# Two-layer transformer trunk with mixed attention and mixture-of-experts

A Trainium2 kernel in Tile, and a series of changes to it. Each change is traced through the code, then its result is given.

The kernel runs two layers over 256 tokens of width 1024: an attention layer (`even` or `odd`), a normalisation, a mixture of 16 experts taken in eight pairs, and a gated per-layer step `ple`. Weights stream as 8 KiB-per-partition chunks in `PLAN` order from `fetch` into the `NBUF` slots of `wp`, and `take` hands each chunk to its reader. Activations live in five reused slots of `big`, matmul results in four "w" and four "acc" banks of PSUM, and many short-lived tiles in pools opened per layer. At p = 2 of the expert loop a runtime `tc.If` block, `overflow`, handles tokens beyond the capacity of 64. The scheduler derives the waits between conflicting accesses from the tiles' reads and writes, and a slot passes to the next tile of its tag once all accesses of the former are done.

## The inputs

The reference program's inputs, by name, type and shape:

~~~text
x: float32 [1, 256, 1024]
p: float32 [2, 1, 256, 256]
rel_bias: float32 [32, 4]
router_w: float32 [1024, 16]
even_w_in: float32 [1, 1024, 3072]
even_w_out: float32 [1, 1024, 1024]
even_lambda: float32 [1, 4, 64]
even_diff_norm: float32 [1, 128]
even_ret_norm: float32 [1, 128]
odd_w_in: float32 [1, 1024, 3088]
odd_b_forget: float32 [1, 16]
odd_w_out: float32 [1, 1024, 1024]
ln_mix_g: float32 [2, 1024]
ln_mix_b: float32 [2, 1024]
ln_ffn_g: float32 [2, 1024]
ln_ffn_b: float32 [2, 1024]
moe_w_gate: float32 [2, 16, 1024, 512]
moe_w_up: float32 [2, 16, 1024, 512]
moe_w_down: float32 [2, 16, 512, 1024]
ple_proj: float32 [2, 256, 1024]
ple_gate: float32 [2, 1024, 1024]
~~~

## The kernel

This version passes the check below. Parts that the changes do not touch are left out, as marked.

~~~python
import math
from contextlib import ExitStack
import numpy as np
import concourse.bass as bass
import concourse.tile as tile
from concourse import mybir
from concourse._compat import with_exitstack
F32 = mybir.dt.float32
FR = mybir.dt.float32r
BF = mybir.dt.bfloat16
I32 = mybir.dt.int32
U32 = mybir.dt.uint32
AF = mybir.ActivationFunctionType
OP = mybir.AluOpType
AX = mybir.AxisListType
D = 1024
S = 256
FF = 512
NE = 16
CAP = 64
ALPHA = 4.0 ** 0.25
EPS = 1e-5
LAM_INIT = 0.8 - 0.6 * math.exp(-0.3 * 0)
NEG = -1e30
DEPTH = 2
def moe_steps(l):
    out = []
    for p in range(8):
        out.append([(n, l, e, kh) for n in ("g", "u") for kh in range(2) for e in (2 * p, 2 * p + 1)])
        if p:
            out.append([("d", l, e, fh) for fh in range(2) for e in (2 * p - 2, 2 * p - 1)])
        if p == 6:
            out.append([("pp", l)])
    out.append([("d", l, e, fh) for fh in range(2) for e in (14, 15)])
    return [c for s in out for c in s]
# ... lines 36 to 42 left out
            def qk(g):
                return [("oqk", g, kh) for kh in range(2)]
            def v(h):
                return [("ov", h, kh) for kh in range(2)]
# ... lines 47 to 51 left out
PLAN = plan()
AT = {k: i for i, k in enumerate(PLAN)}
NCHUNK = len(PLAN)
def piece(inp, key):
    n = key[0]
    def kn(w, k0, c0, nk=4, nc=512):
        return w[k0 * 128:(k0 + nk) * 128, c0:c0 + nc].reshape(nk, 128, nc).transpose(1, 0, 2)
# ... lines 59 to 78 left out
def t5_buckets():
    d = np.maximum(np.arange(256), 1).astype(np.float32)
    large = 16 + (np.log(d / np.float32(16)) / np.float32(math.log(8)) * np.float32(16)).astype(np.int32)
    large = np.minimum(large, 31)
    dist = np.arange(256)
    return np.where(dist < 16, dist, large)
# ... lines 85 to 117 left out
P_MG, P_MB, P_FG, P_FB, P_DG, P_RG, P_RW, P_WF, P_END = 0, 16, 32, 48, 64, 65, 66, 194, 322
def params(inp):
    p = np.zeros((128, P_END), np.float32)
    def col(a):
        return a.reshape(2, 8, 128).transpose(2, 0, 1).reshape(128, 16)
# ... lines 123 to 132 left out
def trunk(ctx: ExitStack, tc, w, xT_d, pT_d, prm_d, rows_d, rb_d, cst_d, e_d, dt_d, out):
    nc = tc.nc
    PE, ACT, DVE, POOL = nc.tensor, nc.scalar, nc.vector, nc.gpsimd
    const = ctx.enter_context(tc.tile_pool(name="const", bufs=1))
    big = ctx.enter_context(tc.tile_pool(name="big", bufs=1))
    wp = ctx.enter_context(tc.tile_pool(name="wp", bufs=NBUF))
    wsp = ctx.enter_context(tc.tile_pool(name="wsp", bufs=NSPL))
    small = ctx.enter_context(tc.tile_pool(name="small", bufs=2))
    psum = ctx.enter_context(tc.tile_pool(name="psum", bufs=4, space=bass.MemoryType.PSUM))
    dram = ctx.enter_context(tc.tile_pool(name="dram", bufs=1, space=bass.MemoryType.DRAM))
    def bank(tag, dt=F32):
        return psum.tile([128, 512], dt, name=tag, tag=tag)
    ahead = {}
    pos = [0]
    def fetch(n=1):
        for _ in range(n):
            i = pos[0]
            if i >= NCHUNK:
                return
            t = wp.tile([128, 2048], F32, name="wt", tag="wt")
            nc.sync.dma_start(out=t, in_=w[i])
            ahead[PLAN[i]] = t
            pos[0] += 1
    def take(*key, n=512):
        while key not in ahead:
            fetch()
        return ahead.pop(key).rearrange("p (k n) -> p k n", n=n)
    cst = const.tile([128, C_END], F32, name="cst")
    prm = const.tile([128, P_END], F32, name="prm")
    def slot(i, name, dt=F32, shape=(128, 8, S)):
        return big.tile(list(shape), dt, name=name, tag=f"s{i}")
    x0 = slot(4, "x0")
    for k in range(4):
        nc.sync.dma_start(out=x0[:, 2 * k:2 * k + 2, :], in_=xT_d[:, 2 * k:2 * k + 2, :])
        if k == 0:
            fetch(1)
    nc.scalar.dma_start(out=cst, in_=cst_d)
    nc.scalar.dma_start(out=prm, in_=prm_d)
    ident = cst[:, C_ID:C_ID + 128]
    trione = cst[:, C_TRI:C_TRI + 256]
    ones = cst[:, C_ONE:C_ONE + 128]
    strict = cst[:, C_STR:C_STR + 128]
    slots = cst[:, C_SL:C_SL + 64]
    i16 = cst[:, C_I16:C_I16 + 16]
    w4 = cst[:, C_W4:C_W4 + 4]
    aident = cst[:, C_AI:C_AI + 128]
    rw = prm[:, P_RW:P_RW + 128].rearrange("p (k e) -> p k e", k=8)
    wf = prm[:, P_WF:P_WF + 128].rearrange("p (k e) -> p k e", k=8)
    identr = const.tile([128, 128], FR, name="identr")
    DVE.tensor_copy(identr, ident)
    mhalf = const.tile([128, 8], F32, name="mhalf")
    POOL.memset(mhalf, -0.5)
    def rsqrt(out_, in_):
        POOL.tensor_tensor(out_, in_, mhalf[:, 0:in_.shape[-1]], op=OP.pow)
    def split(hi, lo, src):
        ACT.activation(hi, src, AF.Copy)
        DVE.tensor_tensor(lo, src, hi, op=OP.subtract)
    def wsplit(wt, j, n=512):
        src = wt.rearrange("p k n -> p (k n)")[:, j * 1024:(j + 1) * 1024]
        hi = wsp.tile([128, 1024], FR, name="whi", tag="whi")
        lo = wsp.tile([128, 1024], FR, name="wlo", tag="wlo")
        split(hi, lo, src)
        return [t.rearrange("p (k n) -> p k n", n=n) for t in (hi, lo)]
    def mm3(o, wa, wb, start, stop):
        for i, (p, q) in enumerate(((0, 0), (1, 0), (0, 1))):
            PE.matmul(o, lhsT=wa[p], rhs=wb[q], start=start and i == 0, stop=stop and i == 2, skip_group_check=True)
    def proj_T(banks, wts, x2, nblk):
        for u in range(4):
            w2 = wsplit(wts[u // 2], u % 2)
            for kk in range(2):
                k = 2 * u + kk
                for b in range(nblk):
                    o = banks[b // 2].rearrange("p (b t) -> p b t", b=2)[:, b % 2, :]
                    mm3(o, [t[:, kk, b * 128:(b + 1) * 128] for t in w2], [t[:, k, :] for t in x2],
                        k == 0 and b % 2 == 0, k == 7)
    def proj_tok(banks, wts, x2):
        for u in range(4):
            w2 = wsplit(wts[u // 2], u % 2)
            for kk in range(2):
                k = 2 * u + kk
                for tt in range(2):
                    mm3(banks[tt], [t[:, k, tt * 128:(tt + 1) * 128] for t in x2], [t[:, kk, :] for t in w2],
                        k == 0, k == 7)
    def norm_stats(banks2, name):
        st = small.tile([128, 2, 6], F32, name=name + "st")
        for i in range(2):
            DVE.bn_stats(st[:, i, :], banks2[i])
        mv = small.tile([128, 2], F32, name=name + "mv")
        DVE.bn_aggr(mv, st)
        ve = small.tile([128, 1], F32, name=name + "ve")
        DVE.tensor_scalar(ve, mv[:, 1:2], EPS / ALPHA ** 2, None, op0=OP.add)
        rs = small.tile([128, 1], F32, name=name + "rs")
        rsqrt(rs, ve)
        return mv[:, 0:1], rs
    def layer_norm_T(acc, dst, g0, b0, tok, parts=None):
        for tt in range(2):
            mu, rs = norm_stats(acc[tt], "ln")
            for nh in range(2):
                DVE.tensor_scalar(tok[:, tt, nh * 512:(nh + 1) * 512], acc[tt][nh], mu, rs,
                                  op0=OP.subtract, op1=OP.mult)
        for kb in range(4):
            pt = bank("w").rearrange("p (b t) -> p b t", b=2)
            for b in range(2):
                for tt in range(2):
                    k = 2 * kb + b
                    PE.transpose(pt[:, b, tt * 128:(tt + 1) * 128], tok[:, tt, k * 128:(k + 1) * 128], ident)
            for b in range(2):
                k = 2 * kb + b
                ACT.activation(dst[:, k, :], pt[:, b, :], AF.Identity, bias=prm[:, b0 + k:b0 + k + 1],
                               scale=prm[:, g0 + k:g0 + k + 1])
                if parts:
                    DVE.tensor_copy(parts[0][:, k, :], dst[:, k, :])
                    DVE.tensor_tensor(parts[1][:, k, :], dst[:, k, :], parts[0][:, k, :], op=OP.subtract)
    def even(x2, y2, acc):
        with ExitStack() as es:
            one = es.enter_context(tc.tile_pool(name="ev1", bufs=1))
            two = es.enter_context(tc.tile_pool(name="ev2", bufs=2))
# ... lines 250 to 253 left out
            rb = one.tile([33, 4], F32, name="rb")
# ... lines 255 to 257 left out
            dt = one.tile([128, 4, 256], F32, name="dt")
            nc.scalar.dma_start(out=dt.rearrange("p h t -> p (h t)"), in_=dt_d)
            lsum = one.tile([128, 2], F32, name="lsum")
            lscr = one.tile([128, 64], F32, name="lscr")
# ... lines 262 to 265 left out
            lexp = one.tile([128, 2], F32, name="lexp")
            ACT.activation(lexp, lsum, AF.Exp)
            nlam = one.tile([128, 1], F32, name="nlam")
# ... lines 269 to 272 left out
            for dst, c0 in ((qaT, 0), (kaT, 512)):
# ... lines 274 to 279 left out
                if c0 == 0:
# ... lines 281 to 284 left out
                    scr = dram.tile([4, 384], F32, name="scr")
# ... lines 286 to 290 left out
            bias = one.tile([128, 4, 384], F32, name="bias")
# ... lines 292 to 299 left out
            def a_scores(h):
                t = two.tile([128, 2, 384], F32, name="t")
                for c in range(2):
                    s = bank("w")
                    r = slice(c * 64, c * 64 + 64)
                    PE.matmul(s[:, 0:256], lhsT=qaT[r, h, 128:256], rhs=kaT[r, h, :], start=True, stop=True)
                    PE.matmul(s[:, 256:384], lhsT=qaT[r, h, 0:128], rhs=kaT[r, h, 0:128], start=True, stop=True)
                    DVE.tensor_tensor(t[:, c, :], s[:, 0:384], bias[:, h, :], op=OP.add)
                nm = two.tile([128, 2, 2], F32, name="nm")
                DVE.tensor_reduce(nm[:, 1, :], t[:, :, 0:256], axis=AX.X, op=OP.max, negate=True)
                DVE.tensor_reduce(nm[:, 0, :], t[:, :, 256:384], axis=AX.X, op=OP.max, negate=True)
                rs = two.tile([128, 2, 2], F32, name="rs")
                for tt, c0, c1 in ((1, 0, 256), (0, 256, 384)):
                    for c in range(2):
                        ACT.activation(t[:, c, c0:c1], t[:, c, c0:c1], AF.Exp, bias=nm[:, tt, c:c + 1],
                                       accum_out=rs[:, tt, c:c + 1])
                ri = two.tile([128, 2, 2], F32, name="ri", bufs=4)
                DVE.reciprocal(ri, rs)
                co = two.tile([128, 2], F32, name="co")
                DVE.scalar_tensor_tensor(co, rs[:, :, 0], nlam, ri[:, :, 1], op0=OP.mult, op1=OP.mult)
                ap = t[:, 0, :]
                for tt, c0, c1 in ((1, 0, 256), (0, 256, 384)):
                    DVE.scalar_tensor_tensor(ap[:, c0:c1], t[:, 1, c0:c1], co[:, tt:tt + 1], t[:, 0, c0:c1],
                                             op0=OP.mult, op1=OP.add)
                pt = bank("w")
                PE.transpose(pt[:, 0:128], ap[:, 256:384], ident)
                PE.transpose(pt[:, 128:256], ap[:, 0:128], ident)
                PE.transpose(pt[:, 256:384], ap[:, 128:256], ident)
                aT = two.tile([128, 384], F32, name="aT", bufs=4)
                ACT.activation(aT, pt[:, 0:384], AF.Copy)
                apT[h] = (aT, ri)
            def tok(c0):
                wts = [take("ein", c0, kh) for kh in range(2)]
                bk = [bank("acc") for _ in range(2)]
                proj_tok(bk, wts, x2)
                return bk
            a_scores(0)
            qk = tok(1536)
            a_scores(1)
            rot = slot(3, "rot", shape=(128, 4, 512))
            for tt in range(2):
                q3 = qk[tt].rearrange("p (h d) -> p h d", d=64)
                ctb = cst[:, C_CT + 64 * tt:C_CT + 64 * tt + 64]
                stb = cst[:, C_ST + 64 * tt:C_ST + 64 * tt + 64]
                DVE.tensor_tensor(rot[:, tt, :].rearrange("p (h d) -> p h d", d=64), q3,
                                  ctb[:, None, :].to_broadcast([128, 8, 64]), op=OP.mult)
                sw = rot[:, 2 + tt, :].rearrange("p (h d) -> p h d", d=64)
                for i in range(2):
                    DVE.tensor_tensor(sw[:, :, 32 * i:32 * i + 32], q3[:, :, 32 - 32 * i:64 - 32 * i],
                                      stb[:, None, 32 * i:32 * i + 32].to_broadcast([128, 8, 32]), op=OP.mult)
                DVE.tensor_tensor(rot[:, tt, :], rot[:, tt, :], sw.rearrange("p h d -> p (h d)"), op=OP.add)
            va = tok(1024)
            va_sb = one.tile([128, 2, 512], F32, name="va_sb")
            for tt in range(2):
                ACT.activation(va_sb[:, tt, :], va[tt], AF.Copy)
            a_scores(2)
            qkT = one.tile([128, 4, 256], F32, name="qkT")
            for i in range(2):
                pt = bank("w").rearrange("p (b t) -> p b t", b=2)
                for b in range(2):
                    for tt in range(2):
                        c = (2 * i + b) * 128
                        PE.transpose(pt[:, b, tt * 128:(tt + 1) * 128], rot[:, tt, c:c + 128], ident)
                ACT.activation(qkT[:, 2 * i:2 * i + 2, :], pt, AF.Copy)
            a_scores(3)
            vb = tok(2048)
            vg = slot(4, "vg", shape=(128, 4, 512))
            vb_sb, sg = vg[:, 0:2, :], vg[:, 2:4, :]
            for tt in range(2):
                ACT.activation(vb_sb[:, tt, :], vb[tt], AF.Copy)
            sT = one.tile([128, 4, 384], F32, name="sT", tag="bias")
            for h in range(4):
                r = slice((h % 2) * 64, (h % 2) * 64 + 64)
                s = bank("w")
                PE.matmul(s[:, 0:256], lhsT=qkT[r, 2 + h // 2, 0:128], rhs=qkT[r, h // 2, :], start=True, stop=True)
                PE.matmul(s[:, 256:384], lhsT=qkT[r, 2 + h // 2, 128:256], rhs=qkT[r, h // 2, 128:256],
                          start=True, stop=True)
                DVE.tensor_tensor(sT[:, h, 0:256], s[:, 0:256], dt[:, h, :], op=OP.mult)
                DVE.tensor_tensor(sT[:, h, 256:384], s[:, 256:384], dt[:, h, 0:128], op=OP.mult)
            gb = tok(2560)
            for tt in range(2):
                ACT.activation(sg[:, tt, :], gb[tt], AF.Silu)
            def pv(src, v, tt, h, o):
                q = slice(h * 128, (h + 1) * 128)
                PE.matmul(o[:, q], lhsT=src[:, tt * 128:(tt + 1) * 128], rhs=v[:, 0, q], start=True, stop=tt == 0)
                if tt:
                    PE.matmul(o[:, q], lhsT=src[:, 256:384], rhs=v[:, 1, q], start=False, stop=True)
            yh, yl = slot(2, "yh", FR), slot(3, "yl", FR)
            y2.extend((yh, yl))
            gs = one.tile([128, 2], F32, name="gs")
            DVE.tensor_scalar(gs[:, 0:1], prm[:, P_DG:P_DG + 1], (1.0 - LAM_INIT) / ALPHA, None, op0=OP.mult)
            DVE.tensor_scalar(gs[:, 1:2], prm[:, P_RG:P_RG + 1], 1.0 / ALPHA, None, op0=OP.mult)
            def to_yT(src, k0, g, tt):
                pt = bank("w").rearrange("p (b t) -> p b t", b=4)
                for h in range(4):
                    PE.transpose(pt[:, h, :], src[:, h * 128:(h + 1) * 128], ident)
                c = slice(tt * 128, (tt + 1) * 128)
                ACT.activation(yh[:, k0:k0 + 4, c], pt, AF.Copy, scale=g)
                DVE.scalar_tensor_tensor(yl[:, k0:k0 + 4, c], pt, g, yh[:, k0:k0 + 4, c],
                                         op0=OP.mult, op1=OP.subtract)
            for tt in range(2):
                o = bank("w")
                for h in range(4):
                    pv(apT[h][0], va_sb, tt, h, o)
                ms = two.tile([128, 4], F32, name="ms")
                sq = two.tile([128, 128], F32, name="sq")
                for h in range(4):
                    ACT.activation(sq, o[:, h * 128:(h + 1) * 128], AF.Square, accum_out=ms[:, h:h + 1])
                ra = two.tile([128, 4], F32, name="ra")
                for h in range(4):
                    DVE.tensor_copy(ra[:, h:h + 1], apT[h][1][:, tt, 0:1])
                v = two.tile([128, 4], F32, name="v")
# ... lines 412 to 414 left out
                sc = two.tile([128, 4], F32, name="sc")
                rsqrt(sc, v)
                DVE.tensor_tensor(sc, sc, ra, op=OP.mult)
                y = two.tile([128, 512], F32, name="ya")
# ... lines 419 to 421 left out
            for tt in range(2):
# ... lines 423 to 425 left out
                st = two.tile([128, 4, 6], F32, name="bst")
                mv = two.tile([128, 4, 2], F32, name="bmv")
# ... lines 428 to 430 left out
                v = two.tile([128, 4], F32, name="bv")
                DVE.tensor_scalar(v, mv[:, :, 1], EPS, None, op0=OP.add)
                sc = two.tile([128, 4], F32, name="bsc")
                rsqrt(sc, v)
                y = two.tile([128, 512], F32, name="ya")
# ... lines 436 to 442 left out
    def out_proj(l, x2, y2, acc):
        for tt in range(2):
            acc.append([bank("acc") for _ in range(2)])
        for tt in range(2):
            for k in range(8):
                for i in range(2):
                    PE.matmul(acc[tt][k // 4][:, (k % 4) * 128:(k % 4 + 1) * 128],
                              lhsT=x2[i][:, k, tt * 128:(tt + 1) * 128], rhs=identr,
                              start=k % 4 == 0 and i == 0, stop=False, skip_group_check=True)
        for kh in range(2):
            for nh in range(2):
                wt = take("wo", l, kh, nh)
                for u in range(2):
                    w2 = wsplit(wt, u)
                    for tt in range(2):
                        for kk in range(2):
                            k = 4 * kh + 2 * u + kk
                            mm3(acc[tt][nh], [t[:, k, tt * 128:(tt + 1) * 128] for t in y2],
                                [t[:, kk, :] for t in w2], False, k == 7)
    def odd(x2, y2, acc):
        with ExitStack() as es:
            one = es.enter_context(tc.tile_pool(name="od1", bufs=1))
            two = es.enter_context(tc.tile_pool(name="od2", bufs=2))
            bf_row = one.tile([128, 16], F32, name="bf_row")
            nc.scalar.dma_start(out=bf_row, in_=bass.AP(tensor=rows_d.tensor, offset=rows_d.offset + 256,
                                                        ap=[[0, 128], [1, 16]]))
            identb = one.tile([128, 128], BF, name="identb")
            DVE.tensor_copy(identb, ident)
            negm = one.tile([128, 128], BF, name="negm")
            DVE.tensor_scalar(negm, strict, NEG, None, op0=OP.mult)
            sel = one.tile([96, 16], BF, name="sel")
# ... lines 474 to 481 left out
            z = one.tile([128, 2, 16], F32, name="z")
            DVE.tensor_tensor(z, zf[:, :, 0:16], bf_row[:, None, :].to_broadcast([128, 2, 16]), op=OP.add)
            az = one.tile([128, 2, 16], F32, name="az")
# ... lines 485 to 487 left out
            lf = one.tile([128, 2, 96], F32, name="lf")
            POOL.memset(lf, 0.0)
            for i in range(3):
                DVE.scalar_tensor_tensor(lf[:, :, 32 * i:32 * i + 16], z, 0.0, az, op0=OP.min, op1=OP.subtract)
            pc = bank("w")
            PE.matmul(pc[0:96, 0:256], lhsT=lf[:, 0, :], rhs=trione, start=True, stop=False, skip_group_check=True)
            PE.matmul(pc[0:96, 128:256], lhsT=lf[:, 1, :], rhs=trione[:, 0:128], start=False, stop=True,
                      skip_group_check=True)
            cum3 = one.tile([96, 256], BF, name="cum3")
            res = one.tile([96, 256], F32, name="res")
            part = one.tile([96, 256], BF, name="part")
# ... lines 499 to 508 left out
            def values(vh):
                wts = [take("ov", vh, kh) for kh in range(2)]
                bk = [bank("acc") for _ in range(2)]
                proj_tok(bk, wts, x2)
                v_sb[vh] = vv[:, 2 * vh:2 * vh + 2, :]
                for tt in range(2):
                    ACT.activation(v_sb[vh][:, tt, :], bk[tt], AF.Copy)
            def qk_proj(g):
                wts = [take("oqk", g, kh) for kh in range(2)]
                bk = [bank("acc") for _ in range(2)]
                proj_T(bk, wts, x2, 4)
                q = two.tile([128, 2, 256], F32, name="qT")
                k = two.tile([128, 2, 256], F32, name="kT")
                ACT.activation(q.rearrange("p b t -> p (b t)"), bk[0], AF.Copy, scale=0.125)
                ACT.activation(k.rearrange("p b t -> p (b t)"), bk[1], AF.Copy)
                return q, k
            def scores(g, b, q, k):
                sb = [bank("w") for _ in range(2)]
                for i in range(2):
                    r = slice(64 * i, 64 * i + 64)
                    PE.matmul(sb[i][:, 0:256], lhsT=q[r, b, 128:256], rhs=k[r, b, :], start=True, stop=False,
                              skip_group_check=True)
                    PE.matmul(sb[i][:, 256:384], lhsT=q[r, b, 0:128], rhs=k[r, b, 0:128], start=False, stop=False,
                              skip_group_check=True)
                ps = []
                for i in range(2):
                    h = 4 * g + 2 * b + i
                    s = sb[i]
                    PE.matmul(s[:, 0:256], lhsT=sel[:, h:h + 1].to_broadcast([96, 128]), rhs=cum3, start=False, stop=False, skip_group_check=True)
                    PE.matmul(s[:, 256:384], lhsT=sel[:, h:h + 1].to_broadcast([96, 128]), rhs=cum3[:, 0:128], start=False, stop=False,
                              skip_group_check=True)
                    PE.matmul(s[:, 128:256], lhsT=identb, rhs=negm, start=False, stop=True, skip_group_check=True)
                    PE.matmul(s[:, 256:384], lhsT=identb, rhs=negm, start=False, stop=True, skip_group_check=True)
                    nm = two.tile([128, 2], F32, name="nm", bufs=4)
                    DVE.tensor_reduce(nm[:, 1:2], s[:, 0:256], axis=AX.X, op=OP.max, negate=True)
                    DVE.tensor_reduce(nm[:, 0:1], s[:, 256:384], axis=AX.X, op=OP.max, negate=True)
                    p = two.tile([128, 384], F32, name="p", bufs=4)
                    rs = two.tile([128, 2], F32, name="rs", bufs=4)
# ... lines 547 to 549 left out
                    ri = two.tile([128, 2], F32, name="ri", bufs=4)
# ... lines 551 to 555 left out
                for i in range(2):
                    pt = bank("w")
                    p = ps[i]
                    PE.transpose(pt[:, 0:128], p[:, 256:384], ident)
                    PE.transpose(pt[:, 128:256], p[:, 0:128], ident)
                    PE.transpose(pt[:, 256:384], p[:, 128:256], ident)
                    t = two.tile([128, 384], F32, name="pT", bufs=4)
                    if i:
# ... lines 564 to 570 left out
                for i in range(2):
                    c = (blk % 4) * 128 + 64 * i
                    r = slice(64 * i, 64 * i + 64)
                    PE.matmul(o[r, 0:256], lhsT=v[:, 0, c:c + 64], rhs=pT[i][:, 0:256], start=True, stop=False,
                              skip_group_check=True)
                    PE.matmul(o[r, 128:256], lhsT=v[:, 1, c:c + 64], rhs=pT[i][:, 256:384], start=False, stop=True,
                              skip_group_check=True)
                ACT.activation(yh[:, blk, :], o[:, 0:256], AF.Copy, scale=1.0 / ALPHA)
# ... lines 579 to 595 left out
    def router(l, hT, keep):
# ... lines 597 to 601 left out
        T = small.tile
        def new(shape, name, dt=F32):
            return T([128] + shape, dt, name=name)
# ... lines 605 to 650 left out
        M = new([2, 16], "r_M")
# ... lines 652 to 654 left out
        PE.matmul(pv[:, 0, :], lhsT=strict, rhs=M[:, 0, :], start=True, stop=True)
        PE.matmul(pv[:, 1, :], lhsT=ones, rhs=M[:, 0, :], start=True, stop=False)
        PE.matmul(pv[:, 1, :], lhsT=strict, rhs=M[:, 1, :], start=False, stop=True)
        PE.matmul(pp[0:1, 32:48], lhsT=ones[:, 0:1], rhs=M[:, 0, :], start=True, stop=False)
        PE.matmul(pp[0:1, 32:48], lhsT=ones[:, 0:1], rhs=M[:, 1, :], start=False, stop=True)
        pos = keep.tile([128, 2, 16], F32, name="r_pos")
        DVE.scalar_tensor_tensor(pos, pv, 1.0, M, op0=OP.add, op1=OP.mult)
# ... lines 662 to 668 left out
        gate = keep.tile([128, 2, 16], F32, name="r_gate")
        DVE.tensor_tensor(gate, eq[:, :, 0, :], eq[:, :, 1, :], op=OP.add)
        fm = small.tile([1, 1], F32, name="r_fm")
        DVE.tensor_reduce(fm, pp[0:1, 32:48], axis=AX.X, op=OP.max)
        fi = keep.tile([1, 1], I32, name="r_fi")
        DVE.tensor_scalar(fi, fm, float(CAP), None, op0=OP.is_gt)
        return pos, gate, fi
    def moe(l, hT, n2, acc, keep, two, free):
            nh_, nl_ = n2
            pos, gate, fi = router(l, hT, keep)
            g0, b0 = P_MG + 8 * l, P_MB + 8 * l
            xg, aT, sT, gsl = {}, {}, {}, {}
            def gather(q):
                sel = two.tile([128, 2, 4 * CAP], FR, name="sel")
# ... lines 683 to 704 left out
                for b in range(2):
                    for tt in range(2):
                        c = slice(b * 128, (b + 1) * 128)
                        PE.transpose(o[:, b, tt * 128:(tt + 1) * 128], s32[:, tt, c], ident)
                        PE.matmul(og[:, 16 * b:16 * b + 16], lhsT=s32[:, tt, c], rhs=gate[:, tt, :],
                                  start=tt == 0, stop=tt == 1, skip_group_check=True)
                st = two.tile([128, 2, 256], FR, name="sT")
                DVE.tensor_copy(st, o)
                sT[q] = st
                gg = two.tile([128, 2], F32, name="gg")
# ... lines 715 to 718 left out
            def gate_up(p):
# ... lines 720 to 731 left out
                a = two.tile([128, FF], F32, name="a")
# ... lines 733 to 735 left out
                for f in range(4):
                    PE.transpose(pt[:, f * 128:(f + 1) * 128], a[:, f * 128:(f + 1) * 128], ident)
                t = two.tile([128, 4, 128], F32, name="aT")
                DVE.tensor_copy(t.rearrange("p f s -> p (f s)"), pt)
                aT[p] = t
            def down(p):
                ws = {}
# ... lines 743 to 746 left out
                for f in range(4):
                    for nh in range(2):
                        for i in range(2):
                            PE.matmul(ob[nh][64 * i:64 * i + 64, :], lhsT=aT[p][:, f, 64 * i:64 * i + 64],
                                      rhs=ws[i, f // 2][:, f % 2, nh * 512:(nh + 1) * 512],
                                      start=f == 0, stop=f == 3)
                y2 = [wsp.tile([128, D], FR, name=n, tag=n) for n in ("whi", "wlo")]
                gg = gsl[p // 2][:, p % 2:p % 2 + 1]
                for nh in range(2):
                    c = slice(nh * 512, (nh + 1) * 512)
                    ACT.activation(y2[0][:, c], ob[nh], AF.Copy, scale=gg)
                    DVE.scalar_tensor_tensor(y2[1][:, c], ob[nh], gg, y2[0][:, c], op0=OP.mult, op1=OP.subtract)
                for tt in range(2):
                    for nh in range(2):
                        for i in range(2):
                            PE.matmul(acc[tt][nh], lhsT=sT[p // 2][:, p % 2, tt * 128:(tt + 1) * 128],
                                      rhs=y2[i][:, nh * 512:(nh + 1) * 512], start=p == 0 and i == 0,
                                      stop=p == 7 and i == 1, skip_group_check=True)
            def residual():
                for tt in range(2):
                    for k in range(8):
                        PE.matmul(acc[tt][k // 4][:, (k % 4) * 128:(k % 4 + 1) * 128],
                                  lhsT=hT[:, k, tt * 128:(tt + 1) * 128], rhs=ident, start=False, stop=False,
                                  skip_group_check=True)
            def overflow():
                T = two.tile
                og = T([128, 2, 16], F32, name="og", tag="og", bufs=1)
                DVE.tensor_scalar(og, pos, float(CAP), 1.0 / ALPHA, op0=OP.is_gt, op1=OP.mult)
                DVE.tensor_tensor(og, og, gate, op=OP.mult)
                for e in range(NE):
                    a = {}
                    for tt in range(2):
                        o = {}
                        for n in ("g", "u"):
                            o[n] = bank("w")
                            for k in range(8):
                                wt = wsp.tile([128, 512], F32, name="ow", tag="whi")
                                nc.sync.dma_start(out=wt, in_=w[AT[n, l, e, k // 4], :,
                                                               (k % 4) * 512:(k % 4 + 1) * 512])
                                PE.matmul(o[n], lhsT=hT[:, k, tt * 128:(tt + 1) * 128], rhs=wt,
                                          start=k == 0, stop=k == 7)
                        at = T([128, FF], F32, name="oa", tag="a")
                        ACT.activation(at, o["g"], AF.Silu)
                        DVE.scalar_tensor_tensor(at, at, og[:, tt, e:e + 1], o["u"], op0=OP.mult, op1=OP.mult)
                        pt = bank("w")
                        for f in range(4):
                            PE.transpose(pt[:, f * 128:(f + 1) * 128], at[:, f * 128:(f + 1) * 128], ident)
                        a[tt] = wsp.tile([128, 4, 128], F32, name="oaT", tag="wlo")
                        ACT.activation(a[tt].rearrange("p f s -> p (f s)"), pt, AF.Copy)
                    for f in range(4):
                        for nh in range(2):
                            wt = wsp.tile([128, 512], F32, name="ow", tag="whi")
                            c = (f % 2) * 1024 + nh * 512
                            nc.sync.dma_start(out=wt, in_=w[AT["d", l, e, f // 2], :, c:c + 512])
                            for tt in range(2):
                                PE.matmul(acc[tt][nh], lhsT=a[tt][:, f, :], rhs=wt, start=False, stop=False,
                                          skip_group_check=True)
            def pp():
                pT = two.tile([128, 2, S], F32, name="pT", tag="pT", bufs=1)
                nc.scalar.dma_start(out=pT, in_=pT_d[l])
                wpp = take("pp", l, n=1024)
                ppT = keep.tile([128, 8, S], F32, name="ppT")
                for kb in range(4):
                    pb = bank("w").rearrange("p (b t) -> p b t", b=2)
                    for b in range(2):
                        for k in range(2):
                            c = (2 * kb + b) * 128
                            PE.matmul(pb[:, b, :], lhsT=wpp[:, k, c:c + 128], rhs=pT[:, k, :],
                                      start=k == 0, stop=k == 1, skip_group_check=True)
                    DVE.tensor_copy(ppT[:, 2 * kb:2 * kb + 2, :], pb)
                return ppT
            for tt in range(2):
                acc.append([bank("acc") for _ in range(2)])
            gather(0)
            for p in range(8):
                gate_up(p)
                if p % 2 == 0 and p < 6:
                    gather(p // 2 + 1)
                if p:
                    down(p - 1)
                if p == 1:
                    residual()
                if p == 2:
                    fetch(NBUF - 4)
                    rv = nc.values_load(fi, min_val=0, max_val=1)
                    with tc.If(rv > 0):
                        overflow()
                if p == PPAT:
                    ppT = pp()
            down(7)
            return ppT
    def ple(l, h2T, h22, ppT, two):
        xh, xl = (slot(3, "xh", FR), slot(0, "xl", FR)) if l < DEPTH - 1 else (None, None)
        for nh in range(2):
            wts = [take("pg", l, nh, kh) for kh in range(2)]
            gb = [bank("acc") for _ in range(2)]
            proj_T(gb, wts, h22, 4)
            for i in range(2):
                k0 = 4 * nh + 2 * i
                th = two.tile([128, 2, S], F32, name="th", tag="a")
                ACT.activation(th, gb[i].rearrange("p (b t) -> p b t", b=2), AF.Tanh, scale=0.5)
                DVE.scalar_tensor_tensor(th, th, 1.0, ppT[:, k0:k0 + 2, :], op0=OP.add, op1=OP.mult)
                xn = two.tile([128, 2, S], F32, name="xn", tag="aT")
                DVE.scalar_tensor_tensor(xn, th, 0.5, h2T[:, k0:k0 + 2, :], op0=OP.mult, op1=OP.add)
                if xh is not None:
                    split(xh[:, k0:k0 + 2, :], xl[:, k0:k0 + 2, :], xn)
                    continue
                for tt in range(2):
                    po = bank("w")
                    for b in range(2):
                        PE.transpose(po[:, b * 128:(b + 1) * 128], xn[:, b, tt * 128:(tt + 1) * 128], ident)
                    ob = two.tile([128, 256], F32, name="ob", tag="a")
                    ACT.activation(ob, po[:, 0:256], AF.Copy)
                    nc.sync.dma_start(out=out[tt * 128:(tt + 1) * 128, k0 * 128:(k0 + 2) * 128], in_=ob)
        return xh, xl
    x2 = slot(0, "xh", FR), slot(1, "xl", FR)
    for k in range(4):
        split(x2[0][:, 2 * k:2 * k + 2, :], x2[1][:, 2 * k:2 * k + 2, :], x0[:, 2 * k:2 * k + 2, :])
    for l in range(DEPTH):
        acc, y2 = [], []
        (even if l == 0 else odd)(x2, y2, acc)
        with ExitStack() as es:
            keep = es.enter_context(tc.tile_pool(name=f"mk{l}", bufs=1))
            two = es.enter_context(tc.tile_pool(name=f"mo{l}", bufs=2))
            sx = (0, 1) if l == 0 else (3, 0)
            n = slot(sx[0], "n", shape=(128, 2, D))
            hT = slot(sx[1], "hT")
            layer_norm_T(acc, hT, P_MG + 8 * l, P_MB + 8 * l, n)
            n2 = slot(4, "nh", FR, (128, 2, D)), slot(2, "nl", FR, (128, 2, D))
            for tt in range(2):
                split(n2[0][:, tt, :], n2[1][:, tt, :], n[:, tt, :])
            acc = []
            ppT = moe(l, hT, n2, acc, keep, two, (sx[0], 3 - 2 * l))
            n = slot(3, "n", shape=(128, 2, D))
            h2T = slot(4, "h2T")
            h22 = slot(2, "h2h", FR), slot(1, "h2l", FR)
            layer_norm_T(acc, h2T, P_FG + 8 * l, P_FB + 8 * l, n, h22)
            x2 = ple(l, h2T, h22, ppT, two)
NBUF = 15
NSPL = 2
PPAT = 6
def kernel(**inputs):
    import concourse.bacc as bacc
    from concourse.bass_utils import run_bass_kernel_spmd
    inp = {k: np.asarray(v) for k, v in inputs.items()}
    c, e, dt = consts()
    arrays = {
        "in_w_dram": np.stack([piece(inp, k) for k in PLAN]),
        "in_xT_dram": inp["x"][0].T.reshape(8, 128, S).transpose(1, 0, 2),
        "in_pT_dram": inp["p"][:, 0].transpose(0, 2, 1).reshape(DEPTH, 2, 128, S).transpose(0, 2, 1, 3),
        "in_prm_dram": params(inp),
        "in_rows_dram": np.concatenate([inp["even_lambda"][0].reshape(-1), inp["odd_b_forget"][0]]),
        "in_rb_dram": np.concatenate([inp["rel_bias"], np.ones((1, 4), np.float32)], 0),
        "in_cst_dram": c,
        "in_e_dram": e,
        "in_dt_dram": dt,
    }
    arrays = {k: np.ascontiguousarray(v) for k, v in arrays.items()}
    nc = bacc.Bacc("TRN2", target_bir_lowering=False, num_devices=1, dynamic_dma_scratch_size=1024)
    args = [nc.dram_tensor(k, v.shape, mybir.dt.from_np(v.dtype), kind="ExternalInput").ap() for k, v in arrays.items()]
    args.append(nc.dram_tensor("out_0_dram", (S, D), F32, kind="ExternalOutput").ap())
    with tile.TileContext(nc) as tc:
        trunk(tc, *args)
    r = run_bass_kernel_spmd(nc, [arrays], core_ids=[0])
    return r.results[0]["out_0_dram"].reshape(1, S, D)
~~~

## The check

Each version is built for the chip and then run in the instruction-level simulator with its race detector on. The run must end, and the outputs must be finite and agree with the reference within bounds. A version can fail by a data race (a PSUM bank conflict among them), a semaphore race, a deadlock, NaN or inf, wrong values, a read of memory that it has not written, or a refusal by the build. The simulator fills memory that was never written with NaN and refuses most reads of bytes that still belong to an earlier tile. Tile gives a tile its slot at its first write; tiles of one tag take their slots in the order in which the code first writes them, while other ready work may be reordered; a deadlock over slots is found when the kernel is built.

## Change 1, to the kernel above

~~~diff
--- before.py
+++ after.py
@@ -367,6 +367,7 @@
             vb_sb, sg = vg[:, 0:2, :], vg[:, 2:4, :]
             for tt in range(2):
                 ACT.activation(vb_sb[:, tt, :], vb[tt], AF.Copy)
+            a_scores(3)
             sT = one.tile([128, 4, 384], F32, name="sT", tag="bias")
             for h in range(4):
                 r = slice((h % 2) * 64, (h % 2) * 64 + 64)
@@ -791,7 +792,7 @@
                         pt = bank("w")
                         for f in range(4):
                             PE.transpose(pt[:, f * 128:(f + 1) * 128], at[:, f * 128:(f + 1) * 128], ident)
-                        a[tt] = wsp.tile([128, 4, 128], F32, name="oaT", tag="wlo")
+                        a[tt] = T([128, 4, 128], F32, name="oaT", tag="aT")
                         ACT.activation(a[tt].rearrange("p f s -> p (f s)"), pt, AF.Copy)
                     for f in range(4):
                         for nh in range(2):
~~~

The change adds a call `a_scores(3)` after the `vb_sb` copies, keeping the earlier one, and takes `oaT` in `overflow` from `two` under tag `aT` instead of `wsp` under `wlo`. Two things are to be checked: whether every `aT` tile of `a_scores` gets a slot without waiting on a later `pv`, and whether both `oaT` tiles get slots without waiting on a later `down`.

`aT` in `a_scores` has bufs=4, and five calls now write one tile each. `apT[h] = (aT, ri)` runs twice for h = 3, so the later `pv` calls read only the second of those tiles. The first has no access after its `AF.Copy`, so its slot comes free and the fifth tile takes it without any `pv`.

In `moe`, `two` has two slots under `aT`. `gate_up(2)` fills one; `down(1)` frees the other ahead of the block at p = 2. The block is scheduled as one unit, and its down-projection matmuls read `a[0]` and `a[1]` for each `wt`, so it needs both slots. The filled one is freed by `down(2)`, behind the block.

The matmuls of `down(2)` write `ob` in PSUM, whose eight banks (the Trainium skill, "PSUM — Partial Sum Buffer") are four "w" and four "acc" slots. `acc` holds the latter, and "w" tiles are first written in code order, the block's `o` before `ob`. The block waits for `down(2)` and `down(2)` for the block: a deadlock.

Verdict: it deadlocks.

Result: the version deadlocked.

~~~text
DeadlockException: Deadlock detected!
Tile oaT_1881 (needed by I-1819, BassTileConditionalBlock from kernel.py::833) is waiting for a slot of tag 'aT' of pool 'mo0' (bufs=2); only 1 of that tag's slots is held (by aT_1678), but this control-flow block can't start until as many are free as its body uses.
Tile wt_4340 (needed by I-4341, InstDMACopy from kernel.py::153) is waiting for a slot of tag 'wt' (without tag= or offset=, a tile's tag is its name) of pool 'wp' (bufs=15); all of that tag's slots are held by wt_1783, wt_1785, wt_1787, wt_1789, wt_1791, wt_1793, wt_1795, wt_1797, wt_1799, wt_1801, wt_1803, wt_4299, wt_4334, wt_4336, wt_4338.
If the tiles on a line above must be live at the same time, raise bufs= for their tag or give some of them another tag.
  line 909, in kernel: with tile.TileContext(nc) as tc:
~~~

## Change 2, to the kernel above

~~~diff
--- before.py
+++ after.py
@@ -361,12 +361,12 @@
                         c = (2 * i + b) * 128
                         PE.transpose(pt[:, b, tt * 128:(tt + 1) * 128], rot[:, tt, c:c + 128], ident)
                 ACT.activation(qkT[:, 2 * i:2 * i + 2, :], pt, AF.Copy)
-            a_scores(3)
             vb = tok(2048)
             vg = slot(4, "vg", shape=(128, 4, 512))
             vb_sb, sg = vg[:, 0:2, :], vg[:, 2:4, :]
             for tt in range(2):
                 ACT.activation(vb_sb[:, tt, :], vb[tt], AF.Copy)
+            a_scores(3)
             sT = one.tile([128, 4, 384], F32, name="sT", tag="bias")
             for h in range(4):
                 r = slice((h % 2) * 64, (h % 2) * 64 + 64)
@@ -791,7 +791,7 @@
                         pt = bank("w")
                         for f in range(4):
                             PE.transpose(pt[:, f * 128:(f + 1) * 128], at[:, f * 128:(f + 1) * 128], ident)
-                        a[tt] = wsp.tile([128, 4, 128], F32, name="oaT", tag="wlo")
+                        a[tt] = T([128, 4, 128], F32, name="oaT", tag="aT")
                         ACT.activation(a[tt].rearrange("p f s -> p (f s)"), pt, AF.Copy)
                     for f in range(4):
                         for nh in range(2):
@@ -882,7 +882,7 @@
             h22 = slot(2, "h2h", FR), slot(1, "h2l", FR)
             layer_norm_T(acc, h2T, P_FG + 8 * l, P_FB + 8 * l, n, h22)
             x2 = ple(l, h2T, h22, ppT, two)
-NBUF = 15
+NBUF = 14
 NSPL = 2
 PPAT = 6
 def kernel(**inputs):
~~~

The change moves `a_scores(3)` to after the `vb_sb` copies, takes `oaT` in `overflow` from `two` under tag `aT`, and lowers `NBUF` to 14. Two things are to be checked: whether the last read of `bias` in `a_scores(3)` precedes the first write of `sT` in its slot, and whether both `oaT` tiles get slots without waiting on a later `down`.

`bias` and `sT` share tag "bias" of `one`, which has one slot. `a_scores(3)` reads `bias[:, h, :]` in two adds into `t`, one per c, and its call stands ahead of `sT` in the code. `sT` takes the slot at its first write, the multiply into `sT[:, h, 0:256]`, after both adds. The adds take their scores from "w" banks, first written in code order, so they wait for no bank behind `sT`.

In `moe`, tag `aT` of `two` has two slots. At the block of p = 2 one holds `aT[2]` from `gate_up(2)`; the other is free once `down(1)` has read `aT[1]`. The block starts as a unit and reads `a[0]` and `a[1]` side by side, so it needs two.

`aT[2]` is released by `down(2)`, behind the block. Its `ob` needs a PSUM bank: `acc` holds the four "acc" slots, and the other four banks, "w", go in code order, to the block's `o` first. Each waits for the other, a deadlock. `NBUF` = 14 only changes how many `wt` chunks pile up behind it.

Verdict: it deadlocks.

Result: the version deadlocked.

~~~text
DeadlockException: Deadlock detected!
Tile oaT_1850 (needed by I-1788, BassTileConditionalBlock from kernel.py::832) is waiting for a slot of tag 'aT' of pool 'mo0' (bufs=2); only 1 of that tag's slots is held (by aT_1649), but this control-flow block can't start until as many are free as its body uses.
Tile wt_4309 (needed by I-4310, InstDMACopy from kernel.py::153) is waiting for a slot of tag 'wt' (without tag= or offset=, a tile's tag is its name) of pool 'wp' (bufs=14); all of that tag's slots are held by wt_1754, wt_1756, wt_1758, wt_1760, wt_1762, wt_1764, wt_1766, wt_1768, wt_1770, wt_1772, wt_4268, wt_4270, wt_4305, wt_4307.
If the tiles on a line above must be live at the same time, raise bufs= for their tag or give some of them another tag.
  line 908, in kernel: with tile.TileContext(nc) as tc:
~~~

## Change 3, to the kernel above

~~~diff
--- before.py
+++ after.py
@@ -882,7 +882,7 @@
             h22 = slot(2, "h2h", FR), slot(1, "h2l", FR)
             layer_norm_T(acc, h2T, P_FG + 8 * l, P_FB + 8 * l, n, h22)
             x2 = ple(l, h2T, h22, ppT, two)
-NBUF = 15
+NBUF = 10
 NSPL = 2
 PPAT = 6
 def kernel(**inputs):
@@ -902,7 +902,7 @@
         "in_dt_dram": dt,
     }
     arrays = {k: np.ascontiguousarray(v) for k, v in arrays.items()}
-    nc = bacc.Bacc("TRN2", target_bir_lowering=False, num_devices=1, dynamic_dma_scratch_size=1024)
+    nc = bacc.Bacc("TRN2", target_bir_lowering=False, num_devices=1)
     args = [nc.dram_tensor(k, v.shape, mybir.dt.from_np(v.dtype), kind="ExternalInput").ap() for k, v in arrays.items()]
     args.append(nc.dram_tensor("out_0_dram", (S, D), F32, kind="ExternalOutput").ap())
     with tile.TileContext(nc) as tc:
~~~

The change lowers `NBUF` from 15 to 10 and drops the argument `dynamic_dma_scratch_size=1024`, so the DMA scratch takes its default size. Two things are to be checked: whether every `wt` tile that `fetch` writes gets one of ten slots without waiting on a read behind it in the code, and whether all pools fit in the SBUF that the default scratch leaves.

`moe_steps` lists for each p eight gate and up chunks, then four down chunks of p - 1, and the loop calls `gate_up(p)` and `down(p - 1)` in that order; "pp" follows at 6, which is `PPAT`. At p = 2 `fetch(NBUF - 4)` writes six chunks ahead. Even with the four of `down(1)` still held, 4 + 6 = 10. The block loads its weights into `wsp`. `gate_up(3)` needs two chunks more, eight in all, and those of `down(2)` wait only for reads by `down(1)` and `gate_up(3)`, ahead of them in the code. Projections such as `values` and `qk_proj` take two chunks and read them at once, well under ten.

A `wt` tile is 2048 × 4 = 8,192 bytes per partition, so five fewer slots free 40,960. The default scratch is 16 KiB per partition (the Trainium skill, "SBUF — State Buffer"), at most 16,384 more than before. `wp` is open throughout, so every SBUF pool opened after it finds at least 24,576 bytes more room and still fits.

Verdict: it passes the check.

Result: the version passed the check.
